# Edge scatter-add: source node features summed into destination nodes

A Trainium2 kernel in Tile, and a series of changes to it. Each change is traced through the code, then its result is given.

The 65536 edges are read as 512 columns of 128, dealt out to `NCH` = 24 chunks, and sorted within each chunk by destination block: triangular matmuls on TensorE give ranks, and one-hot matmuls in `move1` move each edge's code and source block into `sa` and `sbk`. Node features are split on ScalarE and GpSimd into three bf16 parts, kept in `x3` and copied to `x3d` in HBM. For the first `KG` = 10 destination blocks, indirect DMAs fetch rows through `gidx` into the six-slot `xg` pool, and one-hot matmuls built from `gkey` add them in PSUM; for the other 22, `pass2` sorts again by source block, and `blocks` and `product` multiply edge-count matrices by `x3`. Dependencies between tiles follow the order of the code and are turned into semaphore waits by the framework. Ranks that exceed their room set `flag_i`, and then `_general` recomputes the whole output.

## The reference

~~~python
import numpy as np
def setup_inputs():
    num_nodes, num_edges, dim = 4096, 65536, 128
    src = np.random.randint(0, num_nodes, size=num_edges)
    dst = np.random.randint(0, num_nodes, size=num_edges)
    return {
        "node_features": np.random.randn(num_nodes, dim).astype(np.float32),
        "edge_index_src": src.astype(np.int32),
        "edge_index_dst": dst.astype(np.int32),
    }
def reference(node_features: np.ndarray, edge_index_src: np.ndarray,
              edge_index_dst: np.ndarray) -> np.ndarray:
    num_nodes, dim = node_features.shape
    output = np.zeros((num_nodes, dim), dtype=np.float32)
    for i in range(len(edge_index_src)):
        output[edge_index_dst[i]] += node_features[edge_index_src[i]]
    return output
import numpy as _np_drawn
_drawn = setup_inputs
def setup_inputs():
    _np_drawn.random.seed(219964988)
    return _drawn()
~~~

## The kernel

This version passes the check below.

~~~python
from contextlib import ExitStack
import concourse.bass as bass
import concourse.tile as tile
from concourse import bass_utils, mybir
from concourse._compat import with_exitstack
from concourse.masks import make_identity, make_lower_triangular
P = 128
F32 = mybir.dt.float32
BF16 = mybir.dt.bfloat16
I32 = mybir.dt.int32
U16 = mybir.dt.uint16
OP = mybir.AluOpType
AX = mybir.AxisListType
NB = 32
NCH = 24
NJ = 22
NH = NCH // 2
NQ = NCH // 4
QH = NQ // 2
CODE0 = 0x2000
KG = 10
GROUPS = (6, 8, 8)
GE = 2
@with_exitstack
def kernel_body(
    ctx: ExitStack,
    tc: tile.TileContext,
    node_features: bass.AP,
    edge_index_src: bass.AP,
    edge_index_dst: bass.AP,
    out: bass.AP,
):
    nc = tc.nc
    N, D = node_features.shape
    E = edge_index_src.shape[0]
    T = E // P
    src32 = edge_index_src.tensor.reshape([E]).bitcast(I32)
    dst32 = edge_index_dst.tensor.reshape([E]).bitcast(I32)
    cst = ctx.enter_context(tc.tile_pool(name="cst", bufs=1))
    flagp = ctx.enter_context(tc.tile_pool(name="flagp", bufs=1))
    dram = ctx.enter_context(tc.tile_pool(name="dram", bufs=1, space=bass.MemoryType.DRAM))
    fmax = flagp.tile([P, 8], F32, name="fmax")
    flag_i = flagp.tile([1, 1], I32, name="flag_i")
    x3d = dram.tile([N, 3 * P], BF16, name="x3d")
    ident = cst.tile([P, P], F32, name="ident")
    make_identity(nc, ident[:])
    with ExitStack() as fast:
        fast.enter_context(tc.manual_schedule())
        _fast(fast, tc, node_features, src32, dst32, out, ident, fmax, flag_i, x3d, T)
    over = nc.values_load(flag_i[0:1, 0:1], min_val=0, max_val=1)
    with tc.If(over > 0):
        _general(tc, node_features, edge_index_src, edge_index_dst, out, ident)
def _fast(ctx, tc, X, src32, dst32, out, ident, fmax, flag_i, x3d, T):
    nc = tc.nc
    V, S, G, PE = nc.vector, nc.scalar, nc.gpsimd, nc.tensor
    COPY = mybir.ActivationFunctionType.Copy
    sb1 = ctx.enter_context(tc.tile_pool(name="sb1", bufs=1))
    sb2 = ctx.enter_context(tc.tile_pool(name="sb2", bufs=2))
    xg = ctx.enter_context(tc.tile_pool(name="xg", bufs=6))
    ps = ctx.enter_context(tc.tile_pool(name="ps", bufs=2, space=bass.MemoryType.PSUM))
    NT = NCH * NJ
    raw = sb1.tile([P, 7 * NT], I32, name="raw", tag="c1")
    rawd = raw[:, :2 * NT].rearrange("p (t w) -> p t w", w=2)
    raws = raw[:, 2 * NT:4 * NT].rearrange("p (t w) -> p t w", w=2)
    blk_i = raw[:, 4 * NT:5 * NT]
    code_i = raw[:, 5 * NT:6 * NT]
    sblk_i = raw[:, 6 * NT:]
    nc.sync.dma_start(out=rawd[:, :T, :], in_=bass.AP(dst32, 0, [[2 * T, P], [2, T], [1, 2]]))
    nc.scalar.dma_start(out=raws[:, :T, :], in_=bass.AP(src32, 0, [[2 * T, P], [2, T], [1, 2]]))
    V.memset(rawd[:, T:, :], 4096)
    V.memset(raws[:, T:, :], 0)
    NX = 4
    BX = NB // NX
    xf = []
    for i in range(NX):
        xf.append(xg.tile([P, BX, P], F32, name="xf", tag="xg"))
        nc.sync.dma_start(out=xf[i][:], in_=X[i * BX * P:(i + 1) * BX * P, :].rearrange(
            "(s p) f -> p s f", p=P))
    identb = sb1.tile([P, P], BF16, name="identb")
    before = sb1.tile([P, P], BF16, name="before")
    ones = sb1.tile([P, P], BF16, name="ones")
    upto = sb1.tile([P, P], BF16, name="upto")
    iota = sb1.tile([P, P], U16, name="iota")
    iotas = sb1.tile([P, P], U16, name="iotas")
    V.tensor_copy(out=identb[:], in_=ident[:])
    G.memset(ones[:], 1.0)
    G.affine_select(out=before[:], in_=ones[:], pattern=[[1, P]], base=0,
                    channel_multiplier=-1, compare_op=OP.is_gt, fill=0.0)
    G.affine_select(out=upto[:], in_=ones[:], pattern=[[-1, P]], base=0,
                    channel_multiplier=1, compare_op=OP.is_ge, fill=0.0)
    G.iota(iota[:], pattern=[[1, P]], base=0, channel_multiplier=0)
    G.iota(iotas[:], pattern=[[1, P]], base=CODE0 >> 7, channel_multiplier=0)
    p2b = [sb1.tile([P, NCH, P], BF16, name=f"p2b{i}") for i in range(2)]
    for t in p2b:
        G.memset(t[:, :NH, 64:], 0.0)
        G.memset(t[:, NH:, :64], 0.0)
    d_lo = rawd[:, :, 0]
    s_lo = raws[:, :, 0]
    kdh = [sb1.tile([P, NJ, NH], BF16, name=f"kd{h}") for h in range(2)]
    kb = sb1.tile([P, NQ, NJ, 4], BF16, name="kb")
    ka = sb1.tile([P, NQ, NJ, 4], U16, name="ka")
    V.tensor_single_scalar(out=blk_i, in_=d_lo, scalar=7, op=OP.logical_shift_right)
    for h in range(2):
        V.tensor_copy(out=kdh[h][:], in_=blk_i.rearrange("p (j c) -> p j c", c=NCH)[
            :, :, h * NH:(h + 1) * NH])
    oh1 = [sb1.tile([P, NJ, QH, NB, 4], BF16, name=f"oh1{h}", tag=f"o{h}") for h in range(2)]
    cum1 = [None, None]
    def oh1s(h):
        for b in range(NB):
            V.tensor_single_scalar(
                out=oh1[h][:].rearrange("p j q b l -> p (j q) b l")[:, :, b, :],
                in_=kdh[h][:].rearrange("p j (q l) -> p (j q) l", l=4),
                scalar=float(b), op=OP.is_equal)
    oh1s(0)
    oh1s(1)
    V.tensor_scalar(out=code_i, in0=s_lo, scalar1=127, scalar2=7,
                    op0=OP.bitwise_and, op1=OP.logical_shift_left)
    V.scalar_tensor_tensor(out=code_i, in0=d_lo, scalar=127, in1=code_i,
                           op0=OP.bitwise_and, op1=OP.bitwise_or)
    V.tensor_single_scalar(out=sblk_i, in_=s_lo, scalar=7, op=OP.logical_shift_right)
    def by_quad(t):
        return t.rearrange("p (j q l) -> p q j l", q=NQ, l=4)
    x3 = sb1.tile([P, NB, 3, P], BF16, name="x3")
    def x_part(i, v):
        S.copy(out=x3[:, i * BX:(i + 1) * BX, v, :], in_=xf[i][:])
        if v < 2:
            G.tensor_tensor(out=xf[i][:], in0=xf[i][:], in1=x3[:, i * BX:(i + 1) * BX, v, :],
                            op=OP.subtract)
        else:
            nc.sync.dma_start(
                out=x3d[i * BX * P:(i + 1) * BX * P, :].rearrange("(s p) w -> p s w", p=P),
                in_=x3[:, i * BX:(i + 1) * BX, :, :].rearrange("p s v f -> p s (v f)"))
    for i in range(NX):
        x_part(i, 0)
    later = {(0, 3): (0, 1), (0, 7): (1, 1), (0, 11): (2, 1), (0, 15): (3, 1),
             (0, 19): (0, 2), (1, 1): (1, 2), (1, 5): (2, 2), (1, 9): (3, 2)}
    def counts(h):
        cum1[h] = sb1.tile([P, NJ, QH, NB, 4], BF16, name=f"cum1{h}", tag=f"c{h}")
        flat = [t[h][:].rearrange("p j q b l -> p j (q b l)") for t in (cum1, oh1)]
        for j in range(NJ):
            if j % 2 == 0:
                psc = ps.tile([P, 1024], F32, name="psc", tag="psA")
            o = psc[:, (j % 2) * 512:(j % 2) * 512 + 384]
            todo = [(before, flat[1][:, j])]
            if j >= 1:
                todo.append((ones, flat[1][:, j - 1]))
            if j >= 2:
                todo += [(upto, flat[1][:, j - 2]), (identb, flat[0][:, j - 2])]
            for i, (w, rhs) in enumerate(todo):
                PE.matmul(out=o, lhsT=w[:], rhs=rhs, start=i == 0, stop=i == len(todo) - 1)
            S.copy(out=flat[0][:, j], in_=o)
            if (h, j) == (0, 0):
                S.activation(out=kb[:], in_=by_quad(sblk_i), func=COPY, bias=1.0)
                S.activation(out=ka[:], in_=by_quad(code_i), func=COPY, bias=float(CODE0))
            if (h, j) in later:
                x_part(*later[h, j])
    counts(0)
    kab = ka[:].bitcast(BF16)
    v1 = {}
    def spread1(q):
        v1[q] = sb2.tile([P, NJ, 2, NB, 4], BF16, name="v1", tag="t1")
        for k, key in ((0, kab), (1, kb[:])):
            V.tensor_tensor(out=v1[q][:, :, k], in0=oh1[q // QH][:, :, q % QH],
                            in1=key[:, q, :, None, :].to_broadcast([P, NJ, NB, 4]), op=OP.mult)
    rank1 = [sb1.tile([P, QH, 4, NJ, 2], BF16, name=f"rank1{h}") for h in range(2)]
    HJ = NJ // 2
    def ranks(h):
        for i in range(2):
            js = slice(i * HJ, (i + 1) * HJ)
            V.tensor_tensor(out=cum1[h][:, js], in0=cum1[h][:, js], in1=oh1[h][:, js], op=OP.mult)
            psr = ps.tile([P, 512], F32, name="psr", tag="misc")
            for b in range(NB):
                PE.matmul(out=psr[:, :HJ * NH], lhsT=identb[:],
                          rhs=cum1[h][:, js, :, b, :].rearrange("p j q l -> p (j q) l"),
                          start=b == 0, stop=b == NB - 1)
            for k in range(2):
                S.copy(out=rank1[h][:, :, :, js, k],
                       in_=psr[:, :HJ * NH].rearrange("p (j q l) -> p q l j", q=QH, l=4))
    sa = sb1.tile([P, NCH, NB], BF16, name="sa")
    sbk = sb1.tile([P, NCH, NB], BF16, name="sbk")
    def onehot(dst, keys2, n, m=P, io=None):
        io = (io or iota)[:, None, :m].to_broadcast([P, n, m])
        V.tensor_tensor(
            out=dst.rearrange("p i (m k) -> p i m k", k=2),
            in0=io.rearrange("p i (m k) -> p i m k", k=2),
            in1=keys2[:, :, None, :].to_broadcast([P, n, m // 2, 2]), op=OP.is_equal)
    def move1(q):
        psm = ps.tile([P, 512], F32, name="psm", tag="misc")
        for l in range(4):
            if l % 2 == 0:
                p1 = sb2.tile([P, 2, NJ, P], BF16, name="p1", tag="t2")
            onehot(p1[:, l % 2], rank1[q // QH][:, q % QH, l], NJ)
            js = [j for j in range(NJ) if j * NCH + q * 4 + l < T]
            for j in js:
                PE.matmul(out=psm[:, l * 64:(l + 1) * 64], lhsT=p1[:, l % 2, j, :],
                          rhs=v1[q][:, j, :, :, l].rearrange("p k b -> p (k b)"),
                          start=j == js[0], stop=j == js[-1])
        pv = psm[:, :256].rearrange("p (l k b) -> p l k b", l=4, k=2)
        S.copy(out=sa[:, q * 4:q * 4 + 4, :], in_=pv[:, :, 0, :])
        S.copy(out=sbk[:, q * 4:q * 4 + 4, :], in_=pv[:, :, 1, :])
    gidx = sb1.tile([P, NCH, KG], I32, name="gidx")
    gkey = sb1.tile([P, NCH, KG, 2], U16, name="gkey")
    gt1 = sb1.tile([P, 4, KG], I32, name="gt1")
    gt2 = sb1.tile([P, 4, KG], U16, name="gt2")
    gt3 = sb1.tile([P, 4, KG], F32, name="gt3")
    def gather_keys(q):
        cs = slice(q * 4, q * 4 + 4)
        code = sa[:, cs, :KG].bitcast(U16)
        V.tensor_single_scalar(out=gt2[:], in_=code, scalar=7, op=OP.logical_shift_right)
        V.tensor_copy(out=gt1[:], in_=gt2[:])
        V.scalar_tensor_tensor(out=gt3[:], in0=sbk[:, cs, :KG], scalar=128.0, in1=gt1[:],
                               op0=OP.mult, op1=OP.add)
        V.tensor_scalar(out=gidx[:, cs, :], in0=gt3[:], scalar1=-float(P + (CODE0 >> 7)),
                        scalar2=0.0, op0=OP.add, op1=OP.max)
        V.tensor_scalar(out=gt3[:], in0=sbk[:, cs, :KG], scalar1=0.5, scalar2=128.0,
                        op0=OP.is_lt, op1=OP.mult)
        V.tensor_single_scalar(out=gt2[:], in_=code, scalar=127, op=OP.bitwise_and)
        for k in range(2):
            V.tensor_tensor(out=gkey[:, cs, :, k], in0=gt3[:], in1=gt2[:], op=OP.add)
    rows = {}
    def gather(d, q):
        t = xg.tile([P, 4, 3 * P], BF16, name="rows", tag="xg")
        for l in range(4):
            G.indirect_dma_start(
                out=t[:, l, :], out_offset=None, in_=x3d[:, :],
                in_offset=bass.IndirectOffsetOnAxis(ap=gidx[:, q * 4 + l, d:d + 1], axis=0))
        rows[d, q] = t
    psg = {}
    def gather_sum(d, q):
        oh = sb2.tile([P, 4, P], BF16, name="ohg", bufs=6)
        onehot(oh[:], gkey[:, q * 4:q * 4 + 4, d, :], 4)
        if q == 0:
            psg[d] = ps.tile([P, 512], F32, name="psg", tag=f"pso{d % 2 if d < GE else 1}", bufs=1)
        t = rows.pop((d, q))
        for l in range(4):
            PE.matmul(out=psg[d][:, :3 * P], lhsT=oh[:, l, :], rhs=t[:, l, :],
                      start=q == 0 and l == 0, stop=q == NQ - 1 and l == 3)
        if q == NQ - 1:
            finish(d, psg.pop(d))
    def finish(d, pso):
        res = sb2.tile([P, P], F32, name="res")
        V.tensor_reduce(out=res[:], in_=pso[:, :3 * P].rearrange("p (v f) -> p f v", v=3),
                        op=OP.add, axis=AX.X)
        nc.sync.dma_start(out=out[d * P:(d + 1) * P, :], in_=res[:])
    order = [(d, q) for q in range(NQ) for d in range(GE)]
    order += [(d, q) for d in range(GE, KG) for q in range(NQ)]
    issued, summed, ready = 0, 0, 0
    def issue(n):
        nonlocal issued
        while issued < min(n, len(order)):
            gather(*order[issued])
            issued += 1
    def add_up(n):
        nonlocal summed
        while summed < min(n, len(order)):
            issue(min(summed + 6, ready))
            gather_sum(*order[summed])
            summed += 1
    spread1(0)
    ranks(0)
    counts(1)
    for q in range(NQ):
        if q == QH:
            ranks(1)
        move1(q)
        if q + 1 < NQ:
            spread1(q + 1)
        else:
            for h in range(2):
                V.tensor_reduce(out=fmax[:, h:h + 1],
                                in_=rank1[h][:].rearrange("p q l j k -> p (q l j k)"),
                                op=OP.max, axis=AX.X)
        gather_keys(q)
        ready = GE * (q + 1)
        issue(min(summed + 6, ready))
        if q >= 1:
            add_up(GE * q)
    first = [KG + sum(GROUPS[:g]) for g in range(len(GROUPS))]
    keys2 = {}
    def pass2(g):
        d0, gd = first[g], GROUPS[g]
        oh2 = sb1.tile([P, NCH, NB, gd], BF16, name="oh2", tag="o0")
        v2 = sb1.tile([P, NCH, NB, gd], BF16, name="v2", tag="o1")
        for s in range(NB):
            V.tensor_single_scalar(out=oh2[:, :, s, :], in_=sbk[:, :, d0:d0 + gd],
                                   scalar=float(s + 1), op=OP.is_equal)
        yield
        W = NB * gd
        psb = ps.tile([P, 512], F32, name="psb", tag="misc")
        for h in range(2):
            for c in range(NH):
                PE.matmul(out=psb[:, h * W:(h + 1) * W], lhsT=before[:], rhs=oh2[:, h * NH + c],
                          start=c == 0, stop=c == NH - 1)
        cum2 = sb1.tile([P, NCH, NB, gd], BF16, name="cum2", tag="c0")
        for h in range(2):
            S.copy(out=cum2[:, h * NH],
                   in_=psb[:, h * W:(h + 1) * W].rearrange("p (s d) -> p s d", s=NB))
        V.tensor_tensor(out=v2[:], in0=oh2[:],
                        in1=sa[:, :, None, d0:d0 + gd].to_broadcast([P, NCH, NB, gd]), op=OP.mult)
        yield
        cums = cum2[:].rearrange("p (h c) s d -> p h c s d", h=2)
        ohs2 = oh2[:].rearrange("p (h c) s d -> p h c s d", h=2)
        for c in range(1, NH):
            V.tensor_tensor(out=cums[:, :, c], in0=cums[:, :, c - 1], in1=ohs2[:, :, c - 1],
                            op=OP.add)
        yield
        V.tensor_tensor(out=cum2[:], in0=cum2[:], in1=oh2[:], op=OP.mult)
        yield
        psr = ps.tile([P, 512], F32, name="psr2", tag="misc")
        for s in range(NB):
            PE.matmul(out=psr[:, :NCH * gd], lhsT=identb[:], rhs=cum2[:, :, s, :],
                      start=s == 0, stop=s == NB - 1)
        rank2 = sb2.tile([P, gd, NCH, 2], BF16, name="rank2")
        for k in range(2):
            S.copy(out=rank2[:, :, :, k],
                   in_=psr[:, :NCH * gd].rearrange("p (c d) -> p d c", d=gd))
        ps2 = ps.tile([P, 512], F32, name="ps2", tag="misc")
        for d in range(gd):
            p2 = p2b[d % 2]
            for h in range(2):
                cs = slice(h * NH, (h + 1) * NH)
                onehot(p2[:, cs, h * 64:h * 64 + 64], rank2[:, d, cs], NH, 64)
            for c in range(NCH):
                PE.matmul(out=ps2[:, d * NB:(d + 1) * NB], lhsT=p2[:, c, :],
                          rhs=v2[:, c, :, d], start=c == 0, stop=c == NCH - 1)
            if d % 3 == 2 and d < gd - 1:
                yield
        V.tensor_reduce(out=fmax[:, 2 + g:3 + g], in_=rank2[:].rearrange("p d c k -> p (d c k)"),
                        op=OP.max, axis=AX.X)
        yield
        pa = sb2.tile([P, gd, NB], BF16, name="pa")
        S.copy(out=pa[:], in_=ps2[:, :W].rearrange("p (d s) -> p d s", d=gd))
        pau = pa[:].bitcast(U16).rearrange("p d s -> p (d s)")[:, :, None].to_broadcast(
            [P, W, 2])
        slo2 = sb2.tile([P, gd, NB, 2], U16, name="slo2")
        dlo2 = sb2.tile([P, gd, NB, 2], U16, name="dlo2")
        V.tensor_scalar(out=slo2[:].rearrange("p d s k -> p (d s) k"), in0=pau, scalar1=7,
                        scalar2=None, op0=OP.logical_shift_right)
        V.tensor_single_scalar(out=dlo2[:].rearrange("p d s k -> p (d s) k"), in_=pau,
                               scalar=127, op=OP.bitwise_and)
        keys2[g] = (slo2, dlo2)
        yield
    def onehots(g, i):
        oh = sb2.tile([P, 2, NB, P], BF16, name="oh", tag="t2")
        for k, io in ((0, iotas), (1, iota)):
            onehot(oh[:, k], keys2[g][k][:, i], NB, io=io)
        return oh[:, 0], oh[:, 1]
    def blocks(k, oh, a):
        psa = ps.tile([P, 1024], F32, name="psa", tag="psA")
        for i in range(8):
            s = k * 8 + i
            PE.matmul(out=psa[:, i * P:(i + 1) * P], lhsT=oh[0][:, s, :], rhs=oh[1][:, s, :],
                      start=True, stop=True)
        S.copy(out=a[:, k * 8:k * 8 + 8, :], in_=psa[:].rearrange("p (s m) -> p s m", s=8))
    def product(k, a, pso):
        for s in range(k * 8, k * 8 + 8):
            PE.matmul(out=pso[:, :3 * P], lhsT=a[:, s, :],
                      rhs=x3[:, s, :, :].rearrange("p v f -> p (v f)"),
                      start=s == 0, stop=s == NB - 1)
    STEPS = 8
    ready = len(order)
    for i, _ in enumerate(pass2(0)):
        add_up(GE * NQ + i // 2)
    n0 = summed
    prev = None
    slot, slots = 0, sum(GROUPS)
    for g, gd in enumerate(GROUPS):
        gen = pass2(g + 1) if g + 1 < len(GROUPS) else iter(())
        done = 0
        for i in range(gd):
            oh = onehots(g, i)
            while done < -(-STEPS * (i + 1) // gd):
                next(gen, None)
                done += 1
            a = sb2.tile([P, NB, P], BF16, name="a", tag="t1")
            pso = ps.tile([P, 512], F32, name="pso", tag="pso0", bufs=1)
            for k in range(4):
                blocks(k, oh, a)
                if prev is not None:
                    product(k, prev[1], prev[2])
                if prev is not None and k == 3:
                    finish(prev[0], prev[2])
            slot += 1
            add_up(n0 + (len(order) - n0) * slot // slots)
            prev = (first[g] + i, a, pso)
        for _ in gen:
            pass
    for k in range(4):
        product(k, prev[1], prev[2])
    finish(prev[0], prev[2])
    V.tensor_single_scalar(out=fmax[:, :2], in_=fmax[:, :2], scalar=-64.0, op=OP.add)
    fall = sb1.tile([P, 1], F32, name="fall")
    V.tensor_reduce(out=fall[:], in_=fmax[:, :2 + len(GROUPS)], op=OP.max, axis=AX.X)
    psf = ps.tile([P, 512], F32, name="psf", tag="misc")
    PE.transpose(out=psf[:1, :P], in_=fall[:], identity=ident[:])
    fone = sb1.tile([1, 1], F32, name="fone")
    V.tensor_reduce(out=fone[:], in_=psf[:1, :P], op=OP.max, axis=AX.X)
    V.tensor_single_scalar(out=flag_i[:], in_=fone[:], scalar=63.5, op=OP.is_gt)
def _general(tc, X, edge_src, edge_dst, out, ident):
    nc = tc.nc
    N, D = X.shape
    E = edge_src.shape[0]
    with ExitStack() as ctx:
        sb = ctx.enter_context(tc.tile_pool(name="gsb", bufs=1))
        ps = ctx.enter_context(tc.tile_pool(name="gps", bufs=1, space=bass.MemoryType.PSUM))
        strictL = sb.tile([P, P], F32, name="strictL")
        make_lower_triangular(nc, strictL[:], val=1.0, diag=False)
        zt = sb.tile([P, D], F32, name="zt")
        nc.vector.memset(zt[:], 0.0)
        for i in range(N // P):
            nc.gpsimd.dma_start(out=out[i * P:(i + 1) * P, :], in_=zt[:])
        idx = []
        for name, e in (("src", edge_src), ("dst", edge_dst)):
            h = e.tensor.reshape([E]).bitcast(I32)
            idx.append(bass.AP(h, 0, [[2 * P, E // P], [2, P], [1, 1]]))
        with tc.For_i(0, E // P, 1) as j:
            src_col = sb.tile([P, 1], I32, name="src_col")
            dst_col = sb.tile([P, 1], I32, name="dst_col")
            nc.gpsimd.dma_start(out=src_col[:], in_=idx[0][bass.ds(j, 1)].rearrange("o p w -> (o p) w"))
            nc.gpsimd.dma_start(out=dst_col[:], in_=idx[1][bass.ds(j, 1)].rearrange("o p w -> (o p) w"))
            rows = sb.tile([P, D], F32, name="rows")
            nc.gpsimd.indirect_dma_start(
                out=rows[:], out_offset=None, in_=X[:, :],
                in_offset=bass.IndirectOffsetOnAxis(ap=src_col[:, :1], axis=0))
            dst_f = sb.tile([P, 1], F32, name="dst_f")
            nc.vector.tensor_copy(out=dst_f[:], in_=dst_col[:])
            dst_t = ps.tile([P, P], F32, name="dst_t")
            nc.tensor.transpose(out=dst_t[:], in_=dst_f[:].to_broadcast([P, P]), identity=ident[:])
            dst_row = sb.tile([P, P], F32, name="dst_row")
            nc.vector.tensor_copy(out=dst_row[:], in_=dst_t[:])
            same = sb.tile([P, P], F32, name="same")
            nc.vector.tensor_tensor(out=same[:], in0=dst_f[:].to_broadcast([P, P]),
                                    in1=dst_row[:], op=OP.is_equal)
            earlier = sb.tile([P, P], F32, name="earlier")
            nc.vector.tensor_tensor(out=earlier[:], in0=same[:], in1=strictL[:], op=OP.mult)
            cnt = sb.tile([P, 1], F32, name="cnt")
            nc.vector.tensor_reduce(out=cnt[:], in_=earlier[:], op=OP.add, axis=AX.X)
            first = sb.tile([P, 1], F32, name="first")
            nc.vector.tensor_single_scalar(out=first[:], in_=cnt[:], scalar=0.0, op=OP.is_equal)
            sums = ps.tile([P, D], F32, name="sums")
            nc.tensor.matmul(out=sums[:], lhsT=same[:], rhs=rows[:], start=True, stop=True)
            m = sb.tile([P, D], F32, name="m")
            nc.vector.tensor_copy(out=m[:], in_=sums[:])
            use_f = sb.tile([P, 1], F32, name="use_f")
            nc.vector.tensor_scalar(out=use_f[:], in0=dst_f[:], scalar1=float(-N), scalar2=None,
                                    op0=OP.add)
            nc.vector.tensor_scalar(out=use_f[:], in0=use_f[:], scalar1=first[:, :1],
                                    scalar2=float(N), op0=OP.mult, op1=OP.add)
            use = sb.tile([P, 1], I32, name="use")
            nc.vector.tensor_copy(out=use[:], in_=use_f[:])
            nc.gpsimd.indirect_dma_start(
                out=out[:, :], out_offset=bass.IndirectOffsetOnAxis(ap=use[:, :1], axis=0),
                in_=m[:], in_offset=None, compute_op=OP.add, bounds_check=N - 1,
                oob_is_err=False)
_INS = ['node_features', 'edge_index_src', 'edge_index_dst']
_OUTS = [((4096, 128), 'float32')]
def kernel(**inputs):
    import numpy as _np
    import concourse.bacc as _bacc
    import concourse.tile as _tile
    from concourse import mybir as _mybir
    from concourse.bass_utils import run_bass_kernel_spmd as _run
    nc = _bacc.Bacc("TRN2", target_bir_lowering=False, num_devices=1)
    arrays, args = {}, []
    for name in _INS:
        a = _np.ascontiguousarray(inputs[name])
        if a.dtype.kind in "iu":
            a = a.astype(_np.int64)
        arrays[f"in_{name}_dram"] = a
        args.append(nc.dram_tensor(f"in_{name}_dram", a.shape, _mybir.dt.from_np(a.dtype), kind="ExternalInput").ap())
    for i, (shape, dtype) in enumerate(_OUTS):
        dt = _mybir.dt.from_np(_np.dtype(dtype))
        args.append(nc.dram_tensor(f"out_{i}_dram", shape, dt, kind="ExternalOutput").ap())
    with _tile.TileContext(nc) as tc:
        kernel_body(tc, *args)
    r = _run(nc, [arrays], core_ids=[0])
    got = tuple(r.results[0][f"out_{i}_dram"] for i in range(len(_OUTS)))
    return got[0]
~~~

## The check

Each version is built for the chip and then run in the instruction-level simulator with its race detector on. The run must end, and the outputs must be finite and agree with the reference within bounds. A version can fail by a data race (a PSUM bank conflict among them), a semaphore race, a deadlock, NaN or inf, wrong values, a read of memory that it has not written, or a refusal by the build. The simulator fills memory that was never written with NaN and refuses most reads of bytes that still belong to an earlier tile. Tile gives a tile its slot at its first write; tiles of one tag take their slots in the order in which the code first writes them, while other ready work may be reordered; a deadlock over slots is found when the kernel is built.

## Change 1, to the kernel above

~~~diff
--- before.py
+++ after.py
@@ -176,6 +176,9 @@
             for k in range(2):
                 S.copy(out=rank1[h][:, :, :, js, k],
                        in_=psr[:, :HJ * NH].rearrange("p (j q l) -> p q l j", q=QH, l=4))
+    def place(q):
+        at = (q % 2 * QH + q // 2) * 4
+        return slice(at, at + 4)
     sa = sb1.tile([P, NCH, NB], BF16, name="sa")
     sbk = sb1.tile([P, NCH, NB], BF16, name="sbk")
     def onehot(dst, keys2, n, m=P, io=None):
@@ -228,7 +231,7 @@
     psg = {}
     def gather_sum(d, q):
         oh = sb2.tile([P, 4, P], BF16, name="ohg", bufs=6)
-        onehot(oh[:], gkey[:, q * 4:q * 4 + 4, d, :], 4)
+        onehot(oh[:], gkey[:, place(q), d, :], 4)
         if q == 0:
             psg[d] = ps.tile([P, 512], F32, name="psg", tag=f"pso{d % 2 if d < GE else 1}", bufs=1)
         t = rows.pop((d, q))
~~~

The change adds a helper `place(q)` and makes `gather_sum` take its `gkey` columns from `place(q)` instead of `q * 4:q * 4 + 4`. Two things are to be checked: whether the `gkey` columns at `place(q)` are written before `gather_sum` reads them, and whether those columns hold the keys of the same edges whose rows `gather` fetched through `gidx[:, q * 4 + l]`.

With `QH` = 3, `place(1)` is `slice(12, 16)`, while `gather_keys(1)` writes `gkey` at `cs` = 4:8. Columns 12:16 are written only by `gather_keys(3)`. `order` begins (0,0), (1,0), (0,1), (1,1). Trip q = 1 of the quad loop calls `add_up(2)`, whose two sums read `place(0)` = 0:4, already written. On trip q = 2, `gather_keys` has run for quads 0, 1 and 2, so columns 0 to 11 hold data, and `add_up(4)` calls `gather_sum(0, 1)`. Its `onehot` reads `gkey[:, place(q), d, :]` at columns 12:16, one trip ahead of their only writer. That writer stands later in the code and is ordered behind the read, so VectorE takes bytes that were never written.

The rows of (0,1) came through `gidx[:, q * 4 + l, d:d + 1]`, columns 4 to 7, so keys at 12:16 belong to other edges. Quads 1 to 4 are all mismatched this way; only 0 and 5 agree. This second fault would show in compared outputs, and the unwritten read stops the run before any comparison.

Verdict: it reads memory that it has not written, or goes out of bounds.

Result: the version read memory that it had not written, or went out of bounds.

~~~text
RuntimeError: Attempt to read data for sbuf tensor gkey_335 (id: 35) accessed memory that's uninitialized
~~~

## Change 2, to the kernel above

~~~diff
--- before.py
+++ after.py
@@ -176,6 +176,9 @@
             for k in range(2):
                 S.copy(out=rank1[h][:, :, :, js, k],
                        in_=psr[:, :HJ * NH].rearrange("p (j q l) -> p q l j", q=QH, l=4))
+    def place(q):
+        at = (q % 2 * QH + q // 2) * 4
+        return slice(at, at + 4)
     sa = sb1.tile([P, NCH, NB], BF16, name="sa")
     sbk = sb1.tile([P, NCH, NB], BF16, name="sbk")
     def onehot(dst, keys2, n, m=P, io=None):
@@ -196,15 +199,15 @@
                           rhs=v1[q][:, j, :, :, l].rearrange("p k b -> p (k b)"),
                           start=j == js[0], stop=j == js[-1])
         pv = psm[:, :256].rearrange("p (l k b) -> p l k b", l=4, k=2)
-        S.copy(out=sa[:, q * 4:q * 4 + 4, :], in_=pv[:, :, 0, :])
-        S.copy(out=sbk[:, q * 4:q * 4 + 4, :], in_=pv[:, :, 1, :])
+        S.copy(out=sa[:, place(q), :], in_=pv[:, :, 0, :])
+        S.copy(out=sbk[:, place(q), :], in_=pv[:, :, 1, :])
     gidx = sb1.tile([P, NCH, KG], I32, name="gidx")
     gkey = sb1.tile([P, NCH, KG, 2], U16, name="gkey")
     gt1 = sb1.tile([P, 4, KG], I32, name="gt1")
     gt2 = sb1.tile([P, 4, KG], U16, name="gt2")
     gt3 = sb1.tile([P, 4, KG], F32, name="gt3")
     def gather_keys(q):
-        cs = slice(q * 4, q * 4 + 4)
+        cs = place(q)
         code = sa[:, cs, :KG].bitcast(U16)
         V.tensor_single_scalar(out=gt2[:], in_=code, scalar=7, op=OP.logical_shift_right)
         V.tensor_copy(out=gt1[:], in_=gt2[:])
@@ -223,12 +226,12 @@
         for l in range(4):
             G.indirect_dma_start(
                 out=t[:, l, :], out_offset=None, in_=x3d[:, :],
-                in_offset=bass.IndirectOffsetOnAxis(ap=gidx[:, q * 4 + l, d:d + 1], axis=0))
+                in_offset=bass.IndirectOffsetOnAxis(ap=gidx[:, place(q).start + l, d:d + 1], axis=0))
         rows[d, q] = t
     psg = {}
     def gather_sum(d, q):
         oh = sb2.tile([P, 4, P], BF16, name="ohg", bufs=6)
-        onehot(oh[:], gkey[:, q * 4:q * 4 + 4, d, :], 4)
+        onehot(oh[:], gkey[:, place(q), d, :], 4)
         if q == 0:
             psg[d] = ps.tile([P, 512], F32, name="psg", tag=f"pso{d % 2 if d < GE else 1}", bufs=1)
         t = rows.pop((d, q))
~~~

The change stores each quad's columns of `sa`, `sbk`, `gidx` and `gkey` at `place(q)` instead of `q * 4`, in every function that addresses them by quad. Two things are to be checked: whether `place` maps the six quads onto disjoint slices that cover all `NCH` columns, and whether `pass2` computes the right ranks and sums with the chunks of `sa` and `sbk` in that order.

With `QH` = 3, `place` sends quads 0 to 5 to starts 0, 12, 4, 16, 8 and 20. Those six slices of four are disjoint and cover all 24 columns. `move1(q)` writes `sa` and `sbk` there, `gather_keys(q)` reads them and writes `gidx` and `gkey` there, `gather` indexes `place(q).start + l`, and `gather_sum` reads the same slice. Each read follows its writer in code order, and a row's key and index share one column. `rank1` and `v1` keep the quad number on both sides.

`pass2(0)` starts after all six `move1` calls. Its `oh2`, `v2`, `cum2`, `rank2` and `p2b` share one column index. Per half, `psb` counts entries on lower partitions over 12 columns, and `cum2` adds earlier columns, so ranks within a half are distinct whichever chunks it holds. Half 0 now holds quads 0, 2 and 4: 88 + 84 + 84 = 256 of 512 edge columns, averaging 32 entries per cell against 64 places. A rank above 63 reaches `fmax` and selects `_general`. `blocks` sums over the places, so their order changes no sum.

Verdict: it passes the check.

Result: the version passed the check.

## Change 3, on top of change 2

~~~diff
--- before.py
+++ after.py
@@ -118,14 +118,15 @@
     V.scalar_tensor_tensor(out=code_i, in0=d_lo, scalar=127, in1=code_i,
                            op0=OP.bitwise_and, op1=OP.bitwise_or)
     V.tensor_single_scalar(out=sblk_i, in_=s_lo, scalar=7, op=OP.logical_shift_right)
+    oh1s(1)
     def by_quad(t):
         return t.rearrange("p (j q l) -> p q j l", q=NQ, l=4)
     x3 = sb1.tile([P, NB, 3, P], BF16, name="x3")
     def x_part(i, v):
-        S.copy(out=x3[:, i * BX:(i + 1) * BX, v, :], in_=xf[i][:])
+        part = x3[:, i * BX:(i + 1) * BX, v, :]
+        S.activation(out=part, in_=xf[i][:], func=COPY, scale=-1.0)
         if v < 2:
-            G.tensor_tensor(out=xf[i][:], in0=xf[i][:], in1=x3[:, i * BX:(i + 1) * BX, v, :],
-                            op=OP.subtract)
+            G.dma_start(out=xf[i][:], in_=part, accum_op=OP.add)
         else:
             nc.sync.dma_start(
                 out=x3d[i * BX * P:(i + 1) * BX * P, :].rearrange("(s p) w -> p s w", p=P),
~~~

The change repeats `oh1s(1)`, writes `x3` parts through an activation with `scale=-1.0`, and replaces the GpSimd subtraction by an accumulating DMA into `xf[i]`. Two things are to be checked: whether the sign of the parts in `x3` and `x3d` gives `finish` the sum the reference wants, and whether each accumulation leaves the exact remainder in `xf[i]` before the next `x_part` reads it.

`S.activation(out=part, in_=xf[i][:], func=COPY, scale=-1.0)` stores the negated bf16 rounding. For v = 0 `part` is -bf16(x), and the DMA adds it, leaving r1 = x - bf16(x) in `xf[i]`. For v = 1 `part` is -bf16(r1), and for v = 2 it is the negated last remainder. The three parts in `x3` therefore sum to -x, and `x3d` is copied from them. Nothing downstream negates: `gather_sum` multiplies by 0/1 one-hots, `product` by edge counts, and `finish` adds the parts with `op=OP.add`. Every output row is the reference row with its sign reversed.

The remainder itself is right. The Trainium skill's DMA page ties accumulate and cast to GpSimd-issued DMAs, which `G.dma_start` is; bf16 widens exactly, and x minus its rounding fits fp32. The next `x_part` reads `xf[i]` after that write and waits for it. The repeated `oh1s(1)` rewrites identical values from `kdh[1]`. Ranks ignore `x3`, and averages of at most 88 against 128 and 32 against 64 make a run of `_general` unlikely, so the negated rows stand.

Verdict: it gives wrong values.

Result: the version gave wrong values.

~~~text
output 0 (4096, 128): relative error 2.000e+00 (under 2e-2 is asked for); farthest at (1502, 120): -20.854522705078125 for 20.854520797729492
~~~
